# A change to a kernel

A Trainium2 kernel in raw Bass. Each change is traced through the code before it is run; then its result is given, and at the end why.

## The inputs

From the reference program:

~~~python
D_MODEL = 1024
BATCH = 1
SEQ = 256
DEPTH = 2
N_MIXERS = 2
N_REC_LAYERS = (DEPTH + 1) // 2
N_ATT_LAYERS = DEPTH // 2
EPS = 1e-6
D_RNN = D_MODEL
RG_BLOCKS = 4
RG_BW = D_RNN // RG_BLOCKS
CONV_W = 4
RG_C = 8.0
H_ATT = 16
D_QK = 64
D_V = 64
D_LAT = 128
H_IDX = 8
D_IDX = 64
TOPK_MAX = 256
Q_BLOCK = 128
ATT_SCALE = D_QK ** -0.5
IDX_W_SCALE = (H_IDX ** -0.5) * (D_IDX ** -0.5)
ATT_IN_SPLITS = [H_ATT * D_QK,
                 H_ATT * D_QK + D_LAT,
                 H_ATT * D_QK + D_LAT + H_IDX * D_IDX,
                 H_ATT * D_QK + D_LAT + H_IDX * D_IDX + D_IDX]
ATT_IN_DIM = ATT_IN_SPLITS[-1] + H_IDX
NUM_BUCKETS = 32
MAX_DISTANCE = 128
MAX_EXACT = NUM_BUCKETS // 2
D_FF = 4 * D_MODEL
DEPTH_2 = 1
GRID_W = 64
CTX_LEN = 256
D_BRANCH = D_MODEL // 2
NA_HEAD_DIM = 64
NA_HEADS = D_BRANCH // NA_HEAD_DIM
WIN_ROWS = 8
WIN_COLS = 16
Q_COLS = 16
BAND_COLS = min(Q_COLS + WIN_COLS, GRID_W)
SHORT_CONV_W = 3
CONF_CONV_W = 31
N_BRANCH = 3
NEG_INF = -1e30
def setup_inputs(seed=0):
    out = dict(first_inputs(seed))
    for name, value in second_inputs(seed + 1).items():
        if name != "x":
            out[name + "_2"] = value
    return out
def setup_inputs(seed=0):
    import zlib
    import numpy as np
    out = dict(_drawn_inputs(seed))
    spreads = {}
    factors = {'rec_b_a': 8.0,
     'rec_b_x': 8.0,
     'att_kv_norm_g': 7.488,
     'ctx_2': 2.742,
     'q_norm_g_2': 8.0,
     'k_norm_g_2': 8.0,
     'rpb_2': 52.912,
     'conv_conf_b_2': 8.0,
     'ln_conf_g_2': 5.851,
     'ln_conf_b_2': 25.811}
    for name, (base, spread) in spreads.items():
        noise = np.random.default_rng([zlib.crc32(name.encode()), seed]).standard_normal(out[name].shape)
        drawn = base * np.exp(spread * noise) if base else spread * noise
        out[name] = __import__('jax').numpy.asarray(drawn.astype(out[name].dtype))
    for name, factor in factors.items():
        out[name] = (out[name] * factor).astype(out[name].dtype)
    return out
~~~

## The kernel

This version passes the check below. Parts that the changes do not touch are left out, as marked.

~~~python
from contextlib import ExitStack
import numpy as np
import concourse.bass as bass
from concourse import mybir
F32 = mybir.dt.float32
F32R = mybir.dt.float32r
ACT = mybir.ActivationFunctionType
ALU = mybir.AluOpType
P = 128
S = 256
D = 1024
DT = D // P
FF = 4 * D
FT = FF // P
EPS = 1e-6
# ... lines 16 to 18 left out
H1, DH = 16, 64
# ... lines 20 to 27 left out
BT = DB // P
# ... lines 29 to 42 left out
U0 = {}
_u = 0
for _n, _c in STAGES:
    U0[_n] = _u
# ... lines 47 to 52 left out
F0 = {}
_u = 0
for _n, _c in FILLS:
    F0[_n] = _u
# ... lines 57 to 70 left out
class Chain:
# ... lines 72 to 77 left out
    def wait(self, n=None):
        self.eng.wait_ge(self.sem, self.n if n is None else n)
    def link(self, ins):
        self(ins)
        self.wait()
def quads(eng, u0, u1, body):
# ... lines 84 to 91 left out
                body(q, r)
        u += 4 * full
# ... lines 94 to 100 stand in the diff
            return scope.enter_context(nc.sbuf_tensor(name, shape, dt))
        def sem(name):
            return ctx.enter_context(nc.semaphore(name))
# ... lines 104 to 106 left out
        x = sb("x", [P, DT, S])
        xh = sb("xh", [P, 12, S], F32R)
# ... lines 109 to 116 stand in the diff
        rctx = sb("rctx", [P, S])
        sqt = sb("sqt", [P, 2, S])
        acc = sb("acc", [P, 2, S])
        ada = sb("ada", [P, ADA_M, 2])
        ada_pair = sb("ada_pair", [P, 2])
# ... lines 122 to 127 stand in the diff
        hch = sb("hch", [P, DT, S], F32R)
        hcl = sb("hcl", [P, DT, S], F32R)
        with ExitStack() as room5:
# ... lines 131 to 147 stand in the diff
            bc = sb("bc", [P, BT, S], F32, room5)
            cvp = sb("cvp", [P, BT, S + 2], F32, room5)
            bz = sb("bz", [P, BT, S], F32, room5)
            ca = sb("ca", [P, BT, S], F32, room5)
            cg = sb("cg", [P, BT, S], F32, room5)
# ... lines 153 to 158 stand in the diff
            xr = sb("xr", [P, DT, S + CONV_W - 1], F32, room)
            xc = sb("xc", [P, DT, S], F32, room)
# ... lines 161 to 177 left out
        with ExitStack() as room:
# ... lines 179 to 181 left out
            V = sb("V", [P, QB, D], F32, room)
# ... lines 183 to 193 left out
            caus = sb("caus", [P, P + S], F32, room)
# ... lines 195 to 206 left out
        bank = [ctx.enter_context(nc.psum_tensor(f"bank{i}", [P, 512], F32)) for i in range(8)]
        LOGIT = (bank[4], bank[5])
        TURN = bank[6]
        OUTB = bank[7]
        names = """x_loaded cols_loaded consts_loaded rel_loaded w_hi_ready w_lo_ready chunk_used bank_emptied
            act_bank_emptied ada_used ada_summed cond_loaded cond_ready ones_ready x_hi_ready x_lo_ready
            squares_summed sum_in_psum root_ready rstd_ready dve_chain act_chain pool_chain rel_psum rel_table
            rel_stored rel_bias_loaded mask_ready bias_ready bias2_ready k_full v_full kv_emptied gate_ready conv_ready conv_hi conv_lo rg_bank_read lam_parts lam_ready
# ... lines 215 to 222 stand in the diff
        S_ = {n: sem(n) for n in names}
        s_raw = [sem(f"raw_loaded{i}") for i in range(4)]
        s_adaw = [sem(f"ada_loaded{i}") for i in range(2)]
        s_bl = [sem(f"bias_loaded{i}") for i in range(2)]
        def col(name, i=0, n=1):
            return cols[:, C0[name] + i:C0[name] + i + n]
        def wide(ap, n=2):
            return ap.unsqueeze(1).to_broadcast([P, n, S])
        def two(b):
            return b[:, :].rearrange("p (a n) -> p a n", a=2)
        def x5(t):
            return (bb if t < BT else bc)[:, t % BT]
# ... lines 235 to 241 left out
        def _(sp):
            sp.dma_start(x[:], x_in).then_inc(S_["x_loaded"], 16)
            sp.dma_start(cols[:], cols_in).then_inc(S_["cols_loaded"], 16)
# ... lines 245 to 255 left out
        def _(pool):
            ch = Chain(pool, S_["pool_chain"])
# ... lines 258 to 264 stand in the diff
                if i >= 2:
                    pool.wait_ge(S_["ada_used"], i - 1)
                pool.dma_start(ada_raw[:, i % 2], ada_w[i]).then_inc(s_adaw[i % 2], 16)
            def load_ada_beside(q, r, u0):
# ... lines 269 to 271 left out
                elif r % 2:
                    q0, a = u0 // 4 + 1, r // 2
                    pool.wait_ge(S_["ada_used"], q * 2 + (8 + a - 2 * q0 - 1))
                    pool.dma_start(ada_raw[:, a], ada_w[q * 2 + (8 + a - 2 * q0)]).then_inc(s_adaw[a], 16)
            load_ada(0)
# ... lines 277 to 282 stand in the diff
                    pool.wait_ge(S_["sum_in_psum"], k)
                ch.link(G.memset(acc[:], 0.0))
            def add_squares(src, t, dst, last):
                ch.link(G.tensor_tensor(t, src, src, ALU.mult))
                ins = G.tensor_tensor(dst, dst, t, ALU.add)
# ... lines 288 to 291 left out
            def squares_by_pair(src, k, ready, after=None):
                zero_acc(k)
                for j in range(4):
                    ready(j)
                    add_squares(src[:, 2 * j:2 * j + 2], sqt[:], acc[:], j == 3)
                    if after:
                        after(j)
            def squares_by_tile(k, f0, before=None, after=None):
                zero_acc(k)
                for m in range(DT):
                    if before:
                        before(m)
                    pool.wait_ge(S_["bank_emptied"], f0 + m + 1)
# ... lines 305 to 336 left out
            pool.dma_start(caus[:], c_caus).then_inc(S_["wi_loaded"], 16)
            pool.dma_start(relB[:], bass.AP(tensor=rel_scratch.tensor, offset=P - 1,
                                            ap=[[H1 * RLEN - 1, P], [RLEN, H1], [1, S]])).then_inc(S_["rel_bias_loaded"], 16)
            pool.wait_ge(S_["bank_emptied"], F0["lat"] + 1)
            G.tensor_tensor(csq[:], ci[:, 0], ci[:, 0], ALU.mult).then_inc(S_["c_square"], 1)
            squares_by_pair(cx, 3, lambda j: pool.wait_ge(S_["ctx_loaded"], 16))
            pool.wait_ge(S_["rel_bias_loaded"], 16)
            for g in range(NG):
# ... lines 345 to 349 left out
                G.tensor_tensor(bm[:, g % 2].rearrange("p (h k) -> p h k", h=nh), relB[:, 2 * t0 + e:2 * (t0 + nh):2, S - nk:S],
                                am.unsqueeze(1).to_broadcast([P, nh, nk]), ALU.add).then_inc(S_["bias_ready"], 1)
            squares_by_pair(x, 4, lambda j: pool.wait_ge(S_["bank_emptied"], F0["att_out"] + j + 1))
            mlp_squares("1")
            def scale_ctx(m):
                if m == 0:
                    pool.wait_ge(S_["rstd_ready"], 4)
                G.tensor_tensor(cx[:, m], cx[:, m], rctx[:], ALU.mult).then_inc(S_["ctx_scaled"], 1)
# ... lines 358 to 364 stand in the diff
                for qr in range(ROWS):
                    p0 = GRID_W * (qr % 2)
                    pool.dma_start(
                        bl[p0:p0 + GRID_W, h % 2, qr // 2, 0:S].rearrange("p (r c) -> p r c", c=GRID_W),
                        bass.AP(tensor=rpb_in.tensor, offset=(h * RPB_R + 7 - qr) * RPB_C + WIN_COLS - 1,
                                ap=[[H2 * RPB_R * RPB_C - 1, GRID_W], [RPB_C, ROWS], [1, GRID_W]])).then_inc(s_bl[h % 2], 16)
            def mask_bias(h):
                pool.wait_ge(s_bl[h % 2], 64 * (h // 2 + 1))
                G.tensor_tensor(bl[:, h % 2, :, 0:S], bl[:, h % 2, :, 0:S], wide(colm[:]), ALU.add)\
                    .then_inc(S_["bias2_ready"], 1)
            G.memset(bl[:, :, :, S:2 * S], 0.0).then_inc(S_["borders5_ready"], 1)
            load_bias(0)
            load_bias(1)
            G.memset(cvp[:, :, 0:1], 0.0).then_inc(S_["borders5_ready"], 1)
# ... lines 379 to 389 stand in the diff
                load_bias(h)
                mask_bias(h)
            pool.wait_ge(S_["act_bank_emptied"], G0["bz"] + 2)
            ch.link(G.tensor_tensor(bb[:], bb[:], bz[:], ALU.mult))
            pool.wait_ge(S_["short_conv"], BT)
            G.tensor_tensor(bb[:], bb[:], bc[:], ALU.mult).then_inc(S_["yb_ready"], 1)
            pool.wait_ge(S_["outs2_copied"], NG2)
            G.tensor_tensor(oT[:], oT[:], za[:], ALU.mult).then_inc(S_["ya_ready"], 1)
            pool.wait_ge(S_["conf_centred"], 1)
            G.tensor_tensor(ca[:], cu[:], cu[:], ALU.mult).then_inc(S_["conf_squared"], 1)
        @block.tensor
        def _(pe):
            mmul = nc.tensor.matmul
# ... lines 403 to 412 left out
            def gemm(u0, n, f0, rhs, parity=None, banks=(0, 1), s="bank_emptied", first_wait=None, free=None):
                def unit(q, r):
# ... lines 415 to 420 left out
                    for c in range(2):
                        chunk_ready(q, r, c)
                        for k in range(DT):
                            if first_wait is not None and c == 0 and isinstance(q, int) and q * 4 + r == u0:
                                first_wait(k)
                            mm = acc3(b[:, c * S:(c + 1) * S], (2 * r + c) % 4, k * P, *rhs(k), k == 0, k == DT - 1)
                        mm.then_inc(S_["chunk_used"], 1)
                quads(pe, u0, u0 + n, unit)
            def stage(name, rhs, skip=0, n=None, **kw):
                n = NUNITS[name] - skip if n is None else n
                gemm(U0[name] + skip, n, F0[name] + skip, rhs, **kw)
            def xs(k):
# ... lines 433 to 435 left out
            def square_sum(k):
                pe.wait_ge(S_["squares_summed"], k + 1)
                if k:
                    pe.wait_ge(S_["root_ready"], k)
                mmul(TURN[:, 0:S], ones[:], acc[:, 0], start=True, stop=False)
                mmul(TURN[:, 0:S], ones[:], acc[:, 1], start=False, stop=True).then_inc(S_["sum_in_psum"], 1)
# ... lines 442 to 448 left out
            def block_gates(h):
                u = U0[f"w_ax{h}"]
                for i in range(2):
                    chunk_ready(0, 0, 2 * u + i)
                    for e in range(2):
# ... lines 454 to 458 left out
                        for m in range(2):
                            for k in range(2):
                                mm = acc3(bank[2 + b][:, m * S:(m + 1) * S], (2 * u + i) % 4, (e * 4 + m * 2 + k) * P,
# ... lines 462 to 468 left out
            def mlp(name, i, ks):
# ... lines 470 to 474 left out
                def unit(q, r):
# ... lines 476 to 480 left out
                    for c in range(2):
                        chunk_ready(q, r, c)
                        for k in range(8):
# ... lines 484 to 486 left out
                            mm = acc3(b[:, 0:S], (2 * r + c) % 4, k * P, hhi[:, kt], hlo[:, kt], kt == 0, kt == FT - 1)
# ... lines 488 to 502 left out
            for b in range(QB):
                mm = mmul(OUTB[:, 16 + b:17 + b], R[0:1, 0, b * P:(b + 1) * P], ones[0:1, 0:1], start=True, stop=True)
# ... lines 505 to 508 left out
            def dots(g):
# ... lines 510 to 513 left out
                for i in range(2):
                    mm = mmul(LOGIT[g % 2][:, i * nk:(i + 1) * nk], ci[lo:lo + 64, 1 + 2 * j + i, b * P:(b + 1) * P],
# ... lines 516 to 528 left out
            for j in range(DT):
                mm = acc3(bank[j // 2][:, (j % 2) * S:(j % 2 + 1) * S], (2 * u) % 4, j * P, cnh[:], cnl[:], True, True)
# ... lines 531 to 535 left out
            for b in range(QB):
                for hf in range(2):
# ... lines 538 to 543 left out
                    mm = mmul(dst, cnh[:, tok], wl, start=False, stop=True)
                    if 2 * b + hf < 3:
                        mm.then_inc(S_["v_full"], 1)
            mm.then_inc(S_["chunk_used"], 1)
            def logits(g):
# ... lines 549 to 552 left out
                for i in range(nh):
                    lo = 64 * e
                    mm = mmul(dst[:, i * nk:(i + 1) * nk], qT[lo:lo + 64, t0 + i, b * P:(b + 1) * P],
                              kT[lo:lo + 64, t0 + i, 0:nk], start=True, stop=True)
                mm.then_inc(S_["logits_full"], 1)
            def turn(src, depth, ready, copied, done, g):
                pe.wait_ge(S_[ready], g + 1)
# ... lines 560 to 566 stand in the diff
                pe.wait_ge(S_["turned_copied"], g + 1)
                if g:
                    pe.wait_ge(S_["outs_lo"], g)
                for i in range(nh):
                    for kb in range(nk // P):
                        mm = mmul(OUTB[:, i * P:(i + 1) * P], V[:, kb, (t0 + i) * P:(t0 + i + 1) * P],
                                  pT[:, g % 2, i * nk + kb * P:i * nk + (kb + 1) * P],
                                  start=kb == 0, stop=kb == nk // P - 1)
                mm.then_inc(S_["outs_full"], 1)
            pe.wait_ge(S_["consts_loaded"], 16)
# ... lines 577 to 586 left out
                    outs(g - 3)
            pe.wait_ge(S_["outs_lo"], NG)
# ... lines 589 to 594 stand in the diff
                u, f0 = U0[name] + unit, F0[name]
                if unit == 0:
                    pe.wait_ge(S_["bank_emptied"], f0)
                for c in range(2):
                    chunk_ready(0, 0, 2 * u + c)
                    sl = (2 * u + c) % 4
                    for i in range(2):
                        k = 4 * unit + 2 * c + i
                        wh, wl = whi[:, sl, i * 512:(i + 1) * 512], wlo[:, sl, i * 512:(i + 1) * 512]
                        for b in range(QB):
                            tok = slice(b * P, (b + 1) * P)
                            dst = bank[(f0 + b) % 2][:, :]
                            mmul(dst, rh[:, k, tok], wh, start=k == 0, stop=False)
                            mmul(dst, rh[:, k, tok], wl, start=False, stop=False)
# ... lines 609 to 633 stand in the diff
                if g == 0:
                    pe.wait_ge(S_["qk_normed"], 6)
                if g >= 2:
                    pe.wait_ge(S_["logits2_read"], g - 1)
                mmul(dst[:, :], q2[lo:lo + 64, h // 2, b * P:(b + 1) * P], kk[lo:lo + 64, h // 2], start=True, stop=True)\
                    .then_inc(S_["logits2_full"], 1)
            def outs2(g):
# ... lines 641 to 644 left out
                for kb in range(4):
                    mm = mmul(OUTB[:, 0:P], vv[:, kb, (h // 2) * P:(h // 2 + 1) * P], pT2[:, g % 2, kb * P:(kb + 1) * P],
                              start=kb == 0, stop=kb == 3)
                mm.then_inc(S_["outs2_full"], 1)
# ... lines 649 to 670 left out
            for t in range(BT):
                mm = mmul(TURN[:, 0:S], ones[:], cu[:, t], start=t == 0, stop=t == BT - 1)
# ... lines 673 to 676 left out
            for t in range(BT):
                mm = mmul(OUTB[:, 0:S], ones[:], ca[:, t], start=t == 0, stop=t == BT - 1)
            mm.then_inc(S_["conf_var"], 1)
            gemm(U0["gates"] + 7, 5, G0["gates"] + 7, xs, banks=(2, 3), s="act_bank_emptied")
            for i, name in enumerate(("out_a", "out_b", "out_c")):
                pe.wait_ge(S_["ys_lo"], i + 1)
                for j in range(4):
                    emptied(F0[name] + j)
                    C = 2 * U0[name] + j
                    chunk_ready(0, 0, C)
                    for m in range(2):
                        for k in range(BT):
                            mm = acc3(bank[(F0[name] + j) % 2][:, m * S:(m + 1) * S], C % 4, (m * BT + k) * P,
# ... lines 690 to 700 left out
        def _(act):
            A = nc.scalar.activation
            ch = Chain(act, S_["act_chain"])
            def split(q, r):
                for c in range(2):
# ... lines 706 to 709 left out
                    A(whi[:, sl], raw[:, sl], ACT.Copy).then_inc(S_["w_hi_ready"], 1)
# ... lines 711 to 715 left out
            def ahead(u):
                next_split(u // 4, u % 4)
            def x_hi(t, g):
                A(xh[:, t], x[:, t], ACT.Copy, scale=col(g, t)).then_inc(S_["x_hi_ready"], 1)
            def root(k):
                act.wait_ge(S_["sum_in_psum"], k + 1)
                if k:
                    act.wait_ge(S_["rstd_ready"], k)
# ... lines 724 to 730 stand in the diff
            ch.link(A(lamt[:, 0], col("lam", 0, 8), ACT.Abs))
            ch.link(A(lamt[:, 1], lamt[:, 0], ACT.Exp, scale=-1.0))
            A(lamt[:, 2], lamt[:, 1], ACT.Ln, bias=ones[:, 0:1]).then_inc(S_["lam_parts"], 1)
            A(lamt[:, 3], col("lam", 0, 8), ACT.Relu, scale=-1.0).then_inc(S_["lam_parts"], 1)
            ahead(0)
            root(0)
            def conv_hi(j):
                act.wait_ge(S_["conv_ready"], 2 * j + 2)
                A(xch[:, 2 * j:2 * j + 2], xc[:, 2 * j:2 * j + 2], ACT.Copy).then_inc(S_["conv_hi"], 1)
            def gelu(j):
                act.wait_ge(S_["bank_emptied"], F0["gate"] + j + 1)
                A(gate[:, 2 * j:2 * j + 2], gate[:, 2 * j:2 * j + 2], ACT.Gelu_apprx_tanh).then_inc(S_["gate_ready"], 1)
            def sigmoids(h):
                for i, (dst, b) in enumerate(((ra, "b_a"), (iu, "b_x"))):
                    act.wait_ge(S_["chunk_used"], 2 * U0[f"w_ax{h}"] + i + 1)
                    for e in range(4):
                        t = 4 * h + e
                        A(dst[:, t], bank[2 + 2 * i + e // 2][:, (e % 2) * S:(e % 2 + 1) * S], ACT.Sigmoid,
                          bias=col(b, t)).then_inc(S_["rg_bank_read"], 1)
# ... lines 750 to 796 left out
            for j in range(4):
                ahead(U0["rec_out"] + j)
                act.wait_ge(S_["bank_emptied"], F0["rec_out"] + j + 1)
                x_hi(2 * j, "g_mlp0")
                x_hi(2 * j + 1, "g_mlp0")
            def mlp(name, k, g_next, base):
                u0, f0 = U0["up" + name], F0["up" + name]
                def unit(q, r):
                    next_split(q, r)
# ... lines 806 to 812 stand in the diff
                    u = U0["down" + name] + 2 * m
                    ahead(u)
                    ahead(u + 1)
                    act.wait_ge(S_["bank_emptied"], F0["down" + name] + m + 1)
                    if g_next:
                        x_hi(m, g_next)
                    if name == "1":
                        act.wait_ge(S_["ctx_modulated"], m + 1)
                        A(hch[:, m], cx[:, m], ACT.Copy).then_inc(S_["ctx_hi"], 1)
            mlp("0", 1, "g_mix1", 0)
            act.wait_ge(S_["wi_loaded"], 32)
            A(wih[:], wiw[:], ACT.Copy).then_inc(S_["wi_hi"], 1)
# ... lines 825 to 829 left out
            A(crt[:], TURN[:, 0:S], ACT.Sqrt, bias=eps[:], scale=1.0 / LAT).then_inc(S_["c_root"], 1)
# ... lines 831 to 867 left out
            def copy_turned(g):
# ... lines 869 to 871 left out
                A(pT[:, g % 2], TURN[:, :], ACT.Copy).then_inc(S_["turned_copied"], 1)
            for g in range(NG + 3):
# ... lines 874 to 877 left out
                if g >= 3:
# ... lines 879 to 881 left out
                    A(hch[ps, t0:t0 + nh, b * P:(b + 1) * P], OUTB[ps, 0:nh * P].rearrange("p (a n) -> p a n", n=P),
                      ACT.Copy).then_inc(S_["outs_hi"], 1)
            for j in range(4):
                ahead(U0["att_out"] + j)
                act.wait_ge(S_["bank_emptied"], F0["att_out"] + j + 1)
                x_hi(2 * j, "g_mlp1")
# ... lines 888 to 914 stand in the diff
                    act.wait_ge(S_["probs2_turned"], g - 2)
                if g >= 2:
                    act.wait_ge(S_["probs2_ready"], g - 1)
                A(pt2[:, g % 3], lt2[:, g % 2], ACT.Exp, scale=-1.0, bias=nm2[:, g % 2:g % 2 + 1],
                  accum_out=den2[:, g % 2:g % 2 + 1]).then_inc(S_["exp2_ready"], 1)
            def copy_turned2(g):
                act.wait_ge(S_["probs2_turned"], g + 1)
                if g >= 2:
                    act.wait_ge(S_["outs2_full"], g - 1)
                A(pT2[:, g % 2], TURN[:, :], ACT.Copy).then_inc(S_["turned2_copied"], 1)
# ... lines 925 to 982 left out
        def _(dve):
# ... lines 984 to 996 left out
            def ahead(u):
                next_split(u // 4, u % 4)
# ... lines 999 to 1002 left out
            def rstd(k, dst):
                dve.wait_ge(S_["root_ready"], k + 1)
                V_.reciprocal(dst, rt[:]).then_inc(S_["rstd_ready"], 1)
                dve.wait_ge(S_["rstd_ready"], k + 1)
# ... lines 1007 to 1025 left out
            def conv(j):
                for k in range(CONV_W):
                    for t in (2 * j, 2 * j + 1):
# ... lines 1029 to 1031 left out
                        else:
                            ins = V_.scalar_tensor_tensor(xc[:, t], xr[:, t, k:k + S], wk, xc[:, t], ALU.mult, ALU.add)
# ... lines 1034 to 1043 left out
            def h5_lo(t):
                dve.wait_ge(S_["h5_hi"], t + 1)
                V_.tensor_tensor(xl[:, t], x5(t), xh[:, t].bitcast(F32), ALU.subtract).then_inc(S_["h5_lo"], 1)
# ... lines 1047 to 1149 left out
            def mlp(name, i, k, g_next, base):
# ... lines 1151 to 1171 left out
                for m in range(DT):
# ... lines 1173 to 1178 left out
                    if name == "1":
                        dve.wait_ge(S_["ctx_scaled"], m + 1)
                        V_.tensor_scalar(cx[:, m], cx[:, m], gs[:, m, 1:2], ada[:, m, 1:2], ALU.mult, ALU.add)\
                            .then_inc(S_["ctx_modulated"], 1)
                        if m:
                            ctx_lo(m - 1)
                    ahead(u + 1)
                    if name == "0" and len(ADA_DOWN[m]) > 1:
# ... lines 1187 to 1192 stand in the diff
                    ctx_lo(DT - 1)
            mlp("0", 0, 1, "g_mix1", 16)
            dve.wait_ge(S_["ada_used"], ADA_M)
            ch.link(V_.tensor_tensor(ada[:, 0:2 * DT], ada[:, 0:2 * DT],
                                     col("b_ada", 0, 2 * DT).unsqueeze(2).to_broadcast([P, 2 * DT, 2]), ALU.add))
            ch(V_.tensor_tensor(ada[:, 2 * DT:, 0], ada[:, 2 * DT:, 0], col("b_ada", 2 * DT, DT), ALU.add))
            ch.link(V_.tensor_scalar(gs[:], ada[:, DT:2 * DT], 1.0, None, ALU.add))
# ... lines 1200 to 1218 left out
            def scores(g):
# ... lines 1220 to 1222 left out
                for i in range(2):
                    h = 2 * (2 * (g % 4 // 2) + i) + g % 2
                    prev = (caus[:, 0:P] if b == 0 else caus[:, P:P + S]) if h == 0 else dst
                    ins = V_.scalar_tensor_tensor(dst, rl[:, g % 2, i * n:(i + 1) * n], wi[:, b, h:h + 1], prev,
# ... lines 1227 to 1276 left out
            def outs_lo(g):
# ... lines 1278 to 1280 left out
                ins = V_.tensor_tensor(hcl[ps, t, tok], OUTB[ps, 0:nh * P].rearrange("p (a n) -> p a n", n=P),
# ... lines 1282 to 1295 left out
                x_lo(2 * j, "g_mlp1", 24 + 2 * j + 1)
                x_lo(2 * j + 1, "g_mlp1", 24 + 2 * j + 2)
# ... lines 1298 to 1325 stand in the diff
                full(U0[name] + 1)
                for b in range(QB):
                    emptied(V_.tensor_copy(vv[:, a + b], bank[(F0[name] + b) % 2][:, :]))
            copy_values("cv", 2)
            for i in range(2):
                ahead(U0["k"] + i)
# ... lines 1332 to 1354 stand in the diff
                    dve.wait_ge(S_["exp2_ready"], g - 1)
                h, b = g // 2, g % 2
                dve.wait_ge(S_["bias2_ready"], h + 1)
                V_.tensor_tensor_reduce(lt2[:, g % 2], LOGIT[g % 2][:, :], bl[:, h % 2, b], -1.0, 3e38, ALU.add,
                                        ALU.min, nm2[:, g % 2:g % 2 + 1]).then_inc(S_["logits2_read"], 1)
            def norm_probs2(g):
                dve.wait_ge(S_["exp2_ready"], g + 1)
                ch.link(V_.reciprocal(rden2[:, g % 2:g % 2 + 1], den2[:, g % 2:g % 2 + 1]))
                V_.tensor_scalar(pt2[:, g % 3], pt2[:, g % 3], rden2[:, g % 2:g % 2 + 1], None, ALU.mult)\
                    .then_inc(S_["probs2_ready"], 1)
# ... lines 1365 to 1372 left out
            def conf_taps(n):
                for _ in range(min(n, len(taps))):
# ... lines 1375 to 1380 left out
                    else:
                        ins = V_.scalar_tensor_tensor(cu[:, t], up[:, t, k:k + S], wk, cu[:, t], ALU.mult, ALU.add)
# ... lines 1383 to 1386 left out
            for name in ("cg", "za", "cz", "bb", "bc", "bv", "bz"):
                for i in range(2):
# ... lines 1389 to 1395 left out
                    if name == "bv":
                        full(u)
                        if i == 0:
                            dve.wait_ge(S_["borders5_ready"], 5)
                            dve.wait_ge(S_["bank_emptied"], F0["bc"] + 2)
                        emptied(V_.tensor_tensor(cvp[:, t2, 1:S + 1], bc[:, t2], two(bank[(F0[name] + i) % 2]), ALU.mult))
# ... lines 1402 to 1404 left out
                    if name == "za" and i == 0:
# ... lines 1406 to 1412 stand in the diff
            dve.wait_ge(S_["bank_emptied"], F0["bv"] + 2)
            for k in range(SC_W):
                for t in range(BT):
                    wk = col("short_w", k * BT + t)
# ... lines 1417 to 1419 left out
                    ins = V_.scalar_tensor_tensor(bc[:, t], cvp[:, t, k:k + S], wk, bc[:, t], ALU.mult, ALU.add)
# ... lines 1421 to 1459 left out
            for i, name in enumerate(("out_a", "out_b", "out_c")):
                for j in range(4):
# ... lines 1462 to 1472 left out
                    ins = V_.tensor_tensor(dst, dst, g, ALU.add)
# ... lines 1474 to 1492 left out
def bucket(dist):
    import math
    n = np.maximum(dist, 0)
    nf = np.maximum(n, 1).astype(np.float32)
    large = 16 + (np.log(nf / np.float32(16)) / np.float32(math.log(128 / 16)) * np.float32(16)).astype(np.int32)
# ... lines 1498 to 1511 stand in the diff
def lay_weights(i):
    g = {}
    w_in = i["rec_w_in"][0]
    g["xr"], gate = tiles(w_in[:, D:]), tiles(w_in[:, :D])
# ... lines 1516 to 1545 left out
def lay_cols(i):
# ... lines 1547 to 1549 left out
    parts = {"g_mix0": i["norm_mix_g"][0], "g_mlp0": i["norm_mlp_g"][0], "g_mix1": i["norm_mix_g"][1],
# ... lines 1551 to 1553 left out
             "q_g": np.tile(i["q_norm_g_2"][0], 2), "k_g": np.tile(i["k_norm_g_2"][0], 2),
             "short_w": i["conv_short_w_2"][0], "conf_w": i["conv_conf_w_2"][0], "conf_b": i["conv_conf_b_2"][0],
             "ln_g": i["ln_conf_g_2"][0], "ln_b": i["ln_conf_b_2"][0]}
    return np.ascontiguousarray(np.concatenate([c(parts[n]) for n, _ in COLS], 1))
def by_feature(a):
    return np.ascontiguousarray(np.asarray(a).reshape(S, DT, P).transpose(2, 1, 0))
def kernel(**inputs):
# ... lines 1561 to 1567 stand in the diff
        "weights": lay_weights(i), "ada_w": np.ascontiguousarray(ada), "x_in": by_feature(i["x"][0]),
        "ctx_in": by_feature(i["ctx_2"][0]),
# ... lines 1570 to 1576 stand in the diff
    scratch = nc.dram_tensor("rel_scratch", (P, H1, RLEN), F32, kind="Internal").ap()
    out = nc.dram_tensor("out", (P, DT, S), F32, kind="ExternalOutput").ap()
    build(nc, *args, scratch, out)
    r = run(nc, [arrays], core_ids=[0])
    return np.ascontiguousarray(r.results[0]["out"].transpose(2, 1, 0).reshape(1, S, D))
~~~

## The check

Each version is built for the chip and then run in the instruction-level simulator with its race detector on. The run must end, and the outputs must be finite and agree with the reference within bounds. A version can fail by a data race, a semaphore race, a deadlock, NaN or inf, wrong values, a read of memory that it has not written, or a refusal by the build. The simulator fills memory that was never written with NaN and refuses most reads of bytes that still belong to an earlier tile.

## Change 1, to the kernel above

~~~diff
--- before.py
+++ after.py
@@ -94,7 +94,7 @@
     while u < u1:
         body(u // 4, u % 4)
         u += 1
-def build(nc, w, ada_w, x_in, ctx_in, cond_in, cols_in, wi_in, relb_in, rpb_in, c_sq, c_caus, c_oh, c_col,
+def build(nc, w, ada_w, x_in, ctx_in, cond_in, cols_in, wi_in, relb_in, rpb_in, c_ident, c_caus, c_oh, c_grp, c_grpT, c_col,
           rel_scratch, out):
     with ExitStack() as ctx:
         def sb(name, shape, dt=F32, scope=ctx):
@@ -109,8 +109,7 @@
         xl = sb("xl", [P, 12, S], F32R)
         cols = sb("cols", [P, NCOLS])
         ones = sb("ones", [P, P])
-        sq2 = sb("sq2", [P, 2, P])
-        ident, halves = sq2[:, 0], sq2[:, 1]
+        ident = sb("ident", [P, P])
         eps = sb("eps", [P, 1])
         rt = sb("rt", [P, S])
         R = sb("R", [P, 2, S])
@@ -122,6 +121,10 @@
         gs = sb("gs", [P, DT, 2])
         ada_prod = sb("ada_prod", [P, D])
         qg8 = sb("qg8", [P, 1])
+        eps2 = sb("eps2", [P, 1])
+        gfs = sb("gfs", [P, DT])
+        gf2 = sb("gf2", [P, DT])
+        h5_sq, h5_acc, h5_rt, h5_r = (ada_prod[:, i * S:(i + 1) * S] for i in range(4))
         with ExitStack() as room:
             ada_raw = sb("ada_raw", [P, 2, D], F32, room)
             cond = sb("cond", [P, 2, D], F32, room)
@@ -131,17 +134,19 @@
             with ExitStack() as room:
                 q2 = sb("q2", [P, BT, S], F32, room)
                 kk = sb("kk", [P, BT, 2 * S], F32, room)
-                rq = sb("rq", [P, 2, 2, S], F32, room)
                 bl = sb("bl", [P, 2, 2, 2 * S], F32, room)
             gt = sb("gt", [P, 3 * DT, S], F32, room5)
             vv = sb("vv", [P, 4, DB], F32, room5)
             colm = sb("colm", [P, S], F32, room5)
+            grp = sb("grp", [P, 12, 24], F32, room5)
             lt2 = sb("lt2", [P, 2, 512], F32, room5)
             pt2 = sb("pt2", [P, 3, 512], F32, room5)
             pT2 = sb("pT2", [P, 2, 512], F32, room5)
             nm2 = sb("nm2", [P, 2], F32, room5)
             den2 = sb("den2", [P, 2], F32, room5)
             rden2 = sb("rden2", [P, 2], F32, room5)
+            with ExitStack() as room:
+                grpT = sb("grpT", [24, 12, P], F32, room)
             oT = sb("oT", [P, BT, S], F32, room5)
             za = sb("za", [P, BT, S], F32, room5)
             bb = sb("bb", [P, BT, S], F32, room5)
@@ -153,6 +158,7 @@
             up = sb("up", [P, BT, S + CC_W - 1], F32, room5)
             cu = sb("cu", [P, BT, S], F32, room5)
             cz = sb("cz", [P, BT, S], F32, room5)
+        rq, rqi = rctx[0:24], ada_prod[0:24, 0:S]
         merged = vv[:].rearrange("p a (b n) -> p (a b) n", b=2)
         qsq = (cu, cz, bz)
         with ExitStack() as room:
@@ -215,8 +221,8 @@
             decay_ready a2_ready ixc_ready one_minus_a2 rg_scale y_ready y_hi y_lo h_hi h_square h_lo wi_loaded wi_hi wi_lo
             wi_psum c_square c_sum c_root c_normed c_hi c_lo dots_full dots_relu dots_used logits_full logits_read
             exp_ready probs_ready probs_turned turned_copied outs_full outs_hi outs_lo ctx_loaded ctx_scaled
-            ctx_modulated ctx_hi ctx_lo x1_ready x1_scaled h5_ready h5_hi h5_lo consts5_loaded qk_squared qk_sums
-            qk_root qk_normed logits2_full logits2_read exp2_ready probs2_ready probs2_turned
+            ctx_modulated ctx_hi ctx_lo h5_squares h5_sum h5_root h5_ready h5_hi h5_lo consts5_loaded qk_squared qk_sums
+            qk_root qk_rstd qk_spread qk_normed logits2_full logits2_read exp2_ready probs2_ready probs2_turned
             turned2_copied outs2_full outs2_copied conf_in conf_conv conf_sum conf_centred conf_squared conf_var
             conf_root conf_normed conf_act cv_ready short_conv yb_ready ya_ready yc_ready ys_hi ys_lo merged_ready
             merged_hi merged_lo out_ready out_stored borders_ready borders5_ready""".split()
@@ -258,7 +264,7 @@
             G = nc.gpsimd
             pool.dma_start(reloh[:], c_oh).then_inc(S_["rel_loaded"], 16)
             pool.dma_start(relb[:], relb_in).then_inc(S_["rel_loaded"], 16)
-            pool.dma_start(sq2[:], c_sq).then_inc(S_["consts_loaded"], 16)
+            pool.dma_start(ident[:], c_ident).then_inc(S_["consts_loaded"], 16)
             pool.dma_start(cond[:], bass.AP(tensor=cond_in.tensor, offset=0, ap=[[0, P], [1, 2 * D]]))\
                 .then_inc(S_["cond_loaded"], 16)
             def load_ada(i):
@@ -277,6 +283,7 @@
             load_ada(1)
             G.memset(ones[:], 1.0).then_inc(S_["ones_ready"], 1)
             G.memset(eps[:], EPS).then_inc(S_["ones_ready"], 1)
+            G.memset(eps2[:], EPS * EPS).then_inc(S_["ones_ready"], 1)
             G.memset(xr[:, :, 0:CONV_W - 1], 0.0).then_inc(S_["borders_ready"], 1)
             def zero_acc(k):
                 if k:
@@ -358,7 +365,8 @@
             squares_by_tile(5, F0["down1"], scale_ctx)
             pool.wait_ge(S_["ctx_modulated"], DT)
             pool.wait_ge(S_["ctx_lo"], DT)
-            pool.dma_start(colm[:], c_col).then_inc(S_["consts5_loaded"], 16)
+            for dst, src in ((colm[:], c_col), (grp[:], c_grp), (grpT[:], c_grpT)):
+                pool.dma_start(dst, src).then_inc(S_["consts5_loaded"], 16)
             def load_bias(h):
                 if h >= 2:
                     pool.wait_ge(S_["logits2_read"], 2 * (h - 1))
@@ -379,11 +387,10 @@
             G.memset(cvp[:, :, S + 1:S + 2], 0.0).then_inc(S_["borders5_ready"], 1)
             G.memset(up[:, :, 0:CC_W // 2], 0.0).then_inc(S_["borders5_ready"], 1)
             G.memset(up[:, :, S + CC_W // 2:], 0.0).then_inc(S_["borders5_ready"], 1)
-            squares_by_pair(x, 6, lambda j: pool.wait_ge(S_["x1_ready"], 2 * j + 2))
             for i, (src, name) in enumerate(((kk[:, :, S:2 * S], "ck"), (kk[:, :, 0:S], "k"), (q2[:], "q2"))):
                 pool.wait_ge(S_["bank_emptied"], F0[name] + 2)
                 G.tensor_tensor(qsq[i][:], src, src, ALU.mult).then_inc(S_["qk_squared"], 1)
-            pool.wait_ge(S_["consts5_loaded"], 16)
+            pool.wait_ge(S_["consts5_loaded"], 48)
             mask_bias(0)
             mask_bias(1)
             for h in range(2, H2):
@@ -560,7 +567,7 @@
                 if g:
                     pe.wait_ge(S_[copied], g)
                 for i in range(4):
-                    mm = nc.tensor.transpose(TURN[:, i * P:(i + 1) * P], src[:, g % depth, i * P:(i + 1) * P], ident)
+                    mm = nc.tensor.transpose(TURN[:, i * P:(i + 1) * P], src[:, g % depth, i * P:(i + 1) * P], ident[:])
                 mm.then_inc(S_[done], 1)
             def outs(g):
                 b, t0, nh, e, nk = GROUPS[g]
@@ -589,6 +596,8 @@
             stage("att_out", hcs)
             mlp("1", 1, 4)
             stage("ck", hcs, n=1, first_wait=lambda k: pe.wait_ge(S_["ctx_lo"], k + 1))
+            pe.wait_ge(S_["h5_squares"], DT)
+            mmul(OUTB[:, 0:S], ones[:], h5_acc, start=True, stop=True).then_inc(S_["h5_sum"], 1)
             square_sum(5)
             stage("ck", hcs, skip=1)
             def values(name, rh, rlo, unit):
@@ -609,25 +618,26 @@
                             mm = mmul(dst, rlo[:, k, tok], wh, start=False, stop=k == DT - 1)
                     mm.then_inc(S_["chunk_used"], 1)
             values("cv", hch, hcl, 0)
-            square_sum(6)
             values("cv", hch, hcl, 1)
             stage("k", xs, first_wait=lambda k: pe.wait_ge(S_["h5_lo"], k + 1))
             values("v", xh, xl, 0)
             values("v", xh, xl, 1)
             stage("q2", xs)
-            def head_sums(i):
-                pe.wait_ge(S_["qk_squared"], i // 2 + 1)
+            pe.wait_ge(S_["consts5_loaded"], 48)
+            for j in range(12):
+                if j % 4 == 0:
+                    pe.wait_ge(S_["qk_squared"], j // 4 + 1)
+                mm = mmul(OUTB[0:24, 0:S], grp[:, j], qsq[j // 4][:, j % 4], start=j == 0, stop=j == 11)
+            mm.then_inc(S_["qk_sums"], 1)
+            stage("ca", xs, n=1)
+            pe.wait_ge(S_["qk_rstd"], 1)
+            for i in range(6):
                 if i >= 2:
-                    pe.wait_ge(S_["qk_root"], i - 1)
+                    pe.wait_ge(S_["qk_normed"], i - 1)
                 for e in range(2):
-                    mm = mmul(bank[2 + i % 2][:, e * S:(e + 1) * S], halves, qsq[i // 2][:, 2 * (i % 2) + e],
-                              start=True, stop=True)
-                mm.then_inc(S_["qk_sums"], 1)
-            for i in range(4):
-                head_sums(i)
-            stage("ca", xs, n=1)
-            head_sums(4)
-            head_sums(5)
+                    dst = bank[2 + i % 2][:, e * S:(e + 1) * S]
+                    mm = mmul(dst, grpT[:, 2 * i + e], rqi, start=True, stop=True)
+                mm.then_inc(S_["qk_spread"], 1)
             def logits2(g):
                 h, b = g // 2, g % 2
                 dst, lo = LOGIT[g % 2], 64 * (h % 2)
@@ -724,7 +734,7 @@
                 A(rt[:], TURN[:, 0:S], ACT.Sqrt, bias=eps[:], scale=1.0 / D).then_inc(S_["root_ready"], 1)
             act.wait_ge(S_["cols_loaded"], 16)
             act.wait_ge(S_["x_loaded"], 16)
-            act.wait_ge(S_["ones_ready"], 2)
+            act.wait_ge(S_["ones_ready"], 3)
             for t in range(DT):
                 x_hi(t, "g_mix0")
             split(0, 0)
@@ -806,7 +816,7 @@
                     if isinstance(q, int) and q * 4 + r == u0:
                         root(k)
                     act.wait_ge(S_["bank_emptied"], q * 4 + (r + 1 - u0 + f0))
-                    act.wait_ge(S_["ones_ready"], 2)
+                    act.wait_ge(S_["ones_ready"], 3)
                     A(hhi[:, bass.ds(q * 8 + 2 * (r - u0), 2)], tq[:, r % 2], ACT.Square).then_inc(S_["h_hi"], 1)
                 quads(act, u0, u0 + NUNITS["up" + name], unit)
                 for m in range(DT):
@@ -888,27 +898,27 @@
                 x_hi(2 * j + 1, "g_mlp1")
             mlp("1", 4, None, 0)
             ahead(U0["ck"])
+            act.wait_ge(S_["h5_sum"], 1)
+            A(h5_rt, OUTB[:, 0:S], ACT.Sqrt, bias=eps2[:], scale=1.0 / D).then_inc(S_["h5_root"], 1)
             root(5)
-            ahead(U0["ck"] + 1)
-            ahead(U0["cv"])
-            root(6)
-            for t in range(DT):
+            def h5_hi(t):
                 act.wait_ge(S_["h5_ready"], t + 1)
                 A(xh[:, t], x5(t), ACT.Copy).then_inc(S_["h5_hi"], 1)
+            ahead(U0["ck"] + 1)
+            for t in range(3):
+                h5_hi(t)
+            ahead(U0["cv"])
+            for t in range(3, 6):
+                h5_hi(t)
             ahead(U0["cv"] + 1)
+            for t in range(6, DT):
+                h5_hi(t)
             for name in ("k", "v", "q2"):
                 for i in range(2):
                     ahead(U0[name] + i)
-            def head_roots(i):
-                act.wait_ge(S_["qk_sums"], i + 1)
-                if i >= 2:
-                    act.wait_ge(S_["qk_normed"], i - 1)
-                A(rq[:, i % 2], two(bank[2 + i % 2]), ACT.Sqrt, bias=eps[:], scale=1.0 / 64).then_inc(S_["qk_root"], 1)
-            for i in range(4):
-                head_roots(i)
+            act.wait_ge(S_["qk_sums"], 1)
+            A(rq, OUTB[0:24, 0:S], ACT.Sqrt, bias=eps[0:24], scale=1.0 / 64).then_inc(S_["qk_root"], 1)
             ahead(U0["ca"])
-            head_roots(4)
-            head_roots(5)
             def softmax2(g):
                 act.wait_ge(S_["logits2_read"], g + 1)
                 if g >= 3:
@@ -1187,6 +1197,9 @@
                         ada_tile(ADA_DOWN[m][1])
                     full(u + 1)
                     emptied(V_.tensor_tensor(x[:, m], bank[(F0["down" + name] + m) % 2][:, 0:S], x[:, m], ALU.add))
+                    if name == "1":
+                        dve.wait_ge(S_["bank_emptied"], F0["down1"] + m + 1)
+                        norm_squares(m)
                 if g_next:
                     x_lo(DT - 1, g_next, base + DT)
                 if name == "1":
@@ -1298,28 +1311,41 @@
             def ctx_lo(m):
                 dve.wait_ge(S_["ctx_hi"], m + 1)
                 V_.tensor_tensor(hcl[:, m], cx[:, m], hch[:, m].bitcast(F32), ALU.subtract).then_inc(S_["ctx_lo"], 1)
+            def norm_squares(m):
+                dst = h5_sq if m else h5_acc
+                ins = V_.scalar_tensor_tensor(dst, x[:, m], gf2[:, m:m + 1], x[:, m], ALU.mult, ALU.mult)
+                if m:
+                    ch.link(ins)
+                    dve.wait_ge(S_["h5_squares"], m)
+                    ins = V_.tensor_tensor(h5_acc, h5_acc, h5_sq, ALU.add)
+                ins.then_inc(S_["h5_squares"], 1)
+            ch.link(V_.tensor_tensor(gfs[:], gs[:, :, 0], col("g_final", 0, DT), ALU.mult))
+            ch.link(V_.tensor_tensor(gf2[:], col("g_final", 0, DT), col("g_final", 0, DT), ALU.mult))
+            ch.link(V_.tensor_scalar(gf2[:], gf2[:], EPS, None, ALU.add))
             mlp("1", 1, 4, None, 0)
             ahead(U0["ck"])
-            rstd(5, R[:, 0])
-            for t in range(DT):
-                V_.scalar_tensor_tensor(x[:, t], x[:, t], col("g_final", t), R[:, 0], ALU.mult, ALU.mult)\
-                    .then_inc(S_["x1_ready"], 1)
             def copy_out(name, j, dst):
                 full(U0[name] + j)
                 emptied(V_.tensor_copy(dst, two(bank[(F0[name] + j) % 2])))
-            copy_out("ck", 0, kk[:, 0:2, S:2 * S])
-            ahead(U0["ck"] + 1)
-            copy_out("ck", 1, kk[:, 2:4, S:2 * S])
-            ahead(U0["cv"])
-            rstd(6, R[:, 1])
-            dve.wait_ge(S_["x1_ready"], DT)
-            for t in range(DT):
+            def h5(t):
                 if t == 0:
-                    dve.wait_ge(S_["consts5_loaded"], 16)
-                ch.link(V_.scalar_tensor_tensor(x5(t), x[:, t], gs[:, t, 0:1], R[:, 1], ALU.mult, ALU.mult))
+                    dve.wait_ge(S_["h5_root"], 1)
+                    ch.link(V_.reciprocal(h5_r, h5_rt))
+                    dve.wait_ge(S_["consts5_loaded"], 48)
+                ch.link(V_.scalar_tensor_tensor(x5(t), x[:, t], gfs[:, t:t + 1], h5_r, ALU.mult, ALU.mult))
                 V_.tensor_scalar(x5(t), x5(t), ada[:, t, 0:1], None, ALU.add).then_inc(S_["h5_ready"], 1)
                 if t:
                     h5_lo(t - 1)
+            for t in range(3):
+                h5(t)
+            copy_out("ck", 0, kk[:, 0:2, S:2 * S])
+            ahead(U0["ck"] + 1)
+            for t in range(3, 6):
+                h5(t)
+            copy_out("ck", 1, kk[:, 2:4, S:2 * S])
+            ahead(U0["cv"])
+            for t in range(6, DT):
+                h5(t)
             h5_lo(DT - 1)
             ahead(U0["cv"] + 1)
             def copy_values(name, a):
@@ -1332,23 +1358,24 @@
                 copy_out("k", i, kk[:, 2 * i:2 * i + 2, 0:S])
             for i in range(2):
                 ahead(U0["v"] + i)
+            rstd(5, R[:, 0])
+            for t in range(DT):
+                V_.scalar_tensor_tensor(x[:, t], x[:, t], col("g_final", t), R[:, 0], ALU.mult, ALU.mult)
             copy_values("v", 0)
             for i in range(2):
                 ahead(U0["q2"] + i)
                 copy_out("q2", i, q2[:, 2 * i:2 * i + 2])
-            def head_norms(i):
-                dve.wait_ge(S_["qk_root"], i + 1)
-                ch.link(V_.reciprocal(rq[:, i % 2], rq[:, i % 2]))
+            ahead(U0["ca"])
+            dve.wait_ge(S_["qk_root"], 1)
+            V_.reciprocal(rqi, rq).then_inc(S_["qk_rstd"], 1)
+            copy_out("ca", 0, ca[:, 0:2])
+            for i in range(6):
+                dve.wait_ge(S_["qk_spread"], i + 1)
                 e = 2 * (i % 2)
                 dst = (kk[:, e:e + 2, S:2 * S], kk[:, e:e + 2, 0:S], q2[:, e:e + 2])[i // 2]
                 g = qg8[:] if i >= 4 else col("k_g")
-                V_.scalar_tensor_tensor(dst, dst, g, rq[:, i % 2], ALU.mult, ALU.mult).then_inc(S_["qk_normed"], 1)
-            for i in range(4):
-                head_norms(i)
-            ahead(U0["ca"])
-            copy_out("ca", 0, ca[:, 0:2])
-            head_norms(4)
-            head_norms(5)
+                V_.scalar_tensor_tensor(dst, dst, g, two(bank[2 + i % 2]), ALU.mult, ALU.mult)\
+                    .then_inc(S_["qk_normed"], 1)
             def read_logits2(g):
                 dve.wait_ge(S_["logits2_full"], g + 1)
                 if g >= 2:
@@ -1406,7 +1433,7 @@
                         dve.wait_ge(S_["act_bank_emptied"], G0["cg"] + 2)
                         dve.wait_ge(S_["bank_emptied"], F0["ca"] + 2)
                         dve.wait_ge(S_["borders5_ready"], 5)
-                        dve.wait_ge(S_["qk_sums"], 2)
+                        dve.wait_ge(S_["qk_sums"], 1)
                         ch.link(V_.tensor_tensor(up[:, :, CC_W // 2:CC_W // 2 + S], ca[:], cg[:], ALU.mult))
                     if u >= U0["za"]:
                         conf_taps(8)
@@ -1498,14 +1525,17 @@
     return np.where(n < 16, n, np.minimum(large, NB - 1))
 def constants():
     ar = np.arange
-    sq = np.stack([np.eye(P), np.kron(np.eye(2), np.ones((DH, DH)))], 1).astype(np.float32)
+    grp = np.zeros((P, 12, 24), np.float32)
+    for j in range(12):
+        grp[0:64, j, 2 * j] = 1
+        grp[64:, j, 2 * j + 1] = 1
     caus = np.concatenate([np.where(ar(P)[None] <= ar(P)[:, None], 0, MASKED),
                            np.where(ar(S)[None] <= P + ar(P)[:, None], 0, MASKED)], 1).astype(np.float32)
     oh = (bucket(S - 1 - ar(RLEN))[None] == ar(NB)[:, None]).astype(np.float32)
     qc, kc = ar(P)[:, None] % GRID_W, ar(S)[None] % GRID_W
     start = np.clip(qc - WIN_COLS // 2, 0, GRID_W - WIN_COLS)
     colm = np.where((kc >= start) & (kc < start + WIN_COLS), 0, MASKED).astype(np.float32)
-    return sq, caus, oh, colm
+    return np.eye(P, dtype=np.float32), caus, oh, grp, np.ascontiguousarray(grp.transpose(2, 1, 0)), colm
 def tiles(a, m=None):
     K, N = a.shape
     return a.reshape(K // P, P, N // S, 2, P).transpose(2, 1, 3, 0, 4).reshape(N // S, P, -1)
@@ -1561,7 +1591,7 @@
     import concourse.bacc as bacc
     from concourse.bass_utils import run_bass_kernel_spmd as run
     i = {k: np.asarray(v) for k, v in inputs.items()}
-    sq, caus, oh, colm = constants()
+    ident, caus, oh, grp, grpT, colm = constants()
     wi0 = D + LAT + 512 + 64
     ada = i["w_ada_2"][0].T.reshape(ADA_M, P, D)[ADA_ORDER]
     arrays = {
@@ -1570,7 +1600,7 @@
         "cond_in": np.stack([i["c_2"][0], i["c_ctx_2"]]), "cols_in": lay_cols(i),
         "wi_in": np.ascontiguousarray(i["att_w_in"][0][:, wi0:].reshape(DT, P, H_IDX).transpose(1, 0, 2)),
         "relb_in": np.ascontiguousarray(i["rel_bias"]), "rpb_in": np.tile(i["rpb_2"], (GRID_W, 1, 1, 1)),
-        "c_sq": sq, "c_caus": caus, "c_oh": oh, "c_col": colm,
+        "c_ident": ident, "c_caus": caus, "c_oh": oh, "c_grp": grp, "c_grpT": grpT, "c_col": colm,
     }
     nc = bacc.Bacc("TRN2", target_bir_lowering=False, num_devices=1)
     args = [nc.dram_tensor(k, v.shape, F32, kind="ExternalInput").ap() for k, v in arrays.items()]
~~~

### Trace

1. Hunks in order.
- `build` takes `c_ident`, `c_grp`, `c_grpT` instead of `c_sq`; `sq2` becomes `ident`.
- New `eps2`, `gfs`, `gf2`; four [P,256] views of `ada_prod`: `h5_sq`, `h5_acc`, `h5_rt`, `h5_r`.
- The old `rq` goes; `grp` and `grpT` are added, `grpT` in a closed nested room; `rq`, `rqi` become views of `rctx` and `ada_prod`.
- Semaphores: `x1_*` out; `h5_squares`, `h5_sum`, `h5_root`, `qk_rstd`, `qk_spread` in.
- Pool: `eps2` memset, three constant DMAs, `squares_by_pair(x, 6, ...)` removed, consts wait 48.
- PE: sum into OUTB, 24-row head sums, spreads into banks 2/3.
- ACT: `h5_root`, split `h5_hi` groups, one head root.
- DVE: `norm_squares`, `gfs`/`gf2`, `h5` groups, late scaling of `x`, norms reading PSUM.
- Host constants and arrays.

2. Algebra. The old chain was x1 = x·g·r with r = 1/sqrt(mean x² + eps), then r6 = 1/sqrt(mean x1² + eps). The product r·r6 is 1/sqrt(mean(x²g²) + eps·mean(x²) + eps²). `gf2` holds g² + EPS, `eps2` holds EPS², and ACT applies `scale=1.0 / D`. `gfs` is gs·g. The factors agree.

3. `norm_squares`. m=0: the wait for `bank_emptied` F0+1 covers the `x[:, 0]` add; `h5_acc` is written; count 1. m=1: `h5_sq` is linked, the wait for 1 covers `h5_acc`, then the add makes 2. m=7 ends at 8. Is `h5_sq` rewritten while the previous add reads it? The next `dve.wait_ge(S_["bank_emptied"], ...)` is met by an `x` add issued after that add on a strict FIFO engine, so the read is over. The vector page's warning on same-engine read-after-write is met by each link.

4. PE sum. `pe.wait_ge(S_["h5_squares"], DT)` is met by 8 increments. OUTB's last attention readers are covered by `pe.wait_ge(S_["outs_lo"], NG)`; its `outs_hi` reader feeds the attention output projection. The output is [128,256] fp32, half a bank. OUTB is next written by head sums, which need `qk_squared`, hence the k copies, `h5_lo`, `h5_hi`, `h5_ready`, and so `h5_root`, ACT's read.

5. Can the regrouped DVE/ACT order lock? Reading `ahead(u)` as preparing unit u+1 (the body of `next_split`, which it calls, is left out):
- DVE `ahead(ck)` pairs with ACT `ahead(ck)`. PE runs ck unit 0, then the h5 sum and `square_sum(5)`; ACT does both roots. Pool's sixth sum does not need DVE's h5.
- DVE h5(0..2) needs `h5_hi` for 0 and 1. ACT reaches them after `ahead(ck+1)`, whose slots are freed by ck unit 0, already run.
- DVE copies ck 0, does `ahead(ck+1)`, then h5(3). h5(4) needs hi(3), behind ACT `ahead(cv)`; that wants ck unit 1 used, whose low half came from DVE `ahead(ck)`.
- h5(7) needs hi(6), behind ACT `ahead(cv+1)`, which wants cv unit 0. PE's `pe.wait_ge(S_["bank_emptied"], f0)` there needs both ck copies, and both precede h5(6).
No cycle appears.

6. Is `x5(t)` written over live data, now that it is earlier? The DVE waits `consts5_loaded` 48. Pool issues those DMAs after `ctx_modulated` 8 and `ctx_lo` 8, and `ctx_lo(7)` follows the last down1 evacuation, so PE's down1 reads are over. The same chain protects the DMA destinations `grp` and `grpT`. Three DMAs give 48; all waiters want the full count, as the DMA page requires. `xh` rewrites also sit behind `h5_sum`, after the earlier PE reads.

7. `x` scaling moved into the v stage. h5 must read the raw `x`; all eight h5 calls precede it on DVE. Pool's sum 5 concerns the same unscaled x and has finished once `rstd(5, R[:, 0])` passes. The scaling has no increment; the removed wait `x1_ready` DT guarded reads. Later DVE waits on later DVE instructions, such as the linked `up` product, complete after it. The exact final reader is left out.

8. Head sums. `grp[:, j]` is [128,24], moving operand [128,256], output OUTB[0:24]. For j=0 rows 0,1 receive the two halves; j=5 rows 10,11; j=11 rows 22,23. Only j=0 starts, so the other rows gain zeros. Waits at j=0,4,8 are `qk_squared` 1,2,3. ACT reads 24 partitions into `rctx`, whose Pool readers ended with `ctx_scaled`. The reciprocal into `rqi` overwrites `h5_sq`, last used by DVE itself.

9. Head lock? PE needs Pool's q2 square, which needs both q2 copies, issued before DVE's `ahead(ca)`. That step may need ACT's `ahead(ca)`, which follows the head root; ACT waits only for `qk_sums`. PE runs ca unit 0 before asking for `qk_rstd`, and DVE produces it before `copy_out("ca", 0, ...)`. The order closes.

10. Spreads. For i=0 `grpT` indices 0,1; i=3 indices 6,7 (k tiles 2,3); i=5 indices 10,11 (q2 tiles 2,3). This matches `dst`. K=24 with both operands at partition 0. At i=2 the wait is `qk_normed` 1, bank 2's first reader. DVE reads one PSUM tensor and one SBUF tensor, within the one-PSUM-input rule. The two starts in one bank clear bits only, and nothing accumulates there afterwards.

11. Could banks 2/3 be rewritten during DVE's last norms? `logits2(0)` waits `qk_normed` 6. The loop placing it against the cg stage is left out, so its position is not settled; the old ACT root reads needed a guard in the same place, but that alone proves nothing.

12. `grpT` (6144 B) lies under `oT` (4096 B) and half of `za`. Both are written after PE stages issued behind the spreads; matmuls complete in order. The cu reuse waits `qk_sums` 1, now covering all twelve reads.

13. Space: room5 gains 1152 B for `grp`; q2+kk+bl is 20480 B under `gt`'s 24576. Outside, -512 B plus 68 B or so. The total cannot be formed. Host order ident, caus, oh, grp, grpT, col matches the signature. `ones_ready` rises to 3 before `eps2` use.

14. Weighing: no printed line yields a fault. The riskiest new access is DVE's PSUM read of banks 2/3, closed for reuse among spreads by `pe.wait_ge(S_["qk_normed"], i - 1)`. The remaining doubts are the left-out cg placement and the space total. The forecast is a pass.

Verdict before the run: it passes the check (chance of passing: 82 in 100).

### Result

The version passed the check.

## Why change 1 passed

A near version failed with a data race:

~~~text
RaceCondition: Single-core race (core 0)
WRITE(vv) without proper synchronization with prior op WRITE(bl) which is Pool instruction #177, but this WRITE is only synchronized with Pool instructions through #173.
Prior Instruction I-532 :  PL Memset out=[dt.float32@bl_set+256:[[2048, 128], [512, 4], [1, 256]]] mode=Const constant=0  update:S[borders5_ready]++1
Current Instruction I-9622 : DVE TensorCopy wait:S[chunk_used]>=196 out=[dt.float32@vv_set:[[2048, 128], [1, 512]]] in=[dt.float32@bank1_set:[[512, 128], [1, 512]]]  update:S[bank_emptied]++1
~~~

From that version to this one:

~~~diff
--- before.py
+++ after.py
@@ -135,10 +135,9 @@
                 q2 = sb("q2", [P, BT, S], F32, room)
                 kk = sb("kk", [P, BT, 2 * S], F32, room)
-                grpT = sb("grpT", [24, 12, P], F32, room)
                 bl = sb("bl", [P, 2, 2, 2 * S], F32, room)
-            grp = sb("grp", [P, 12, 24], F32, room5)
             gt = sb("gt", [P, 3 * DT, S], F32, room5)
             vv = sb("vv", [P, 4, DB], F32, room5)
             colm = sb("colm", [P, S], F32, room5)
+            grp = sb("grp", [P, 12, 24], F32, room5)
             lt2 = sb("lt2", [P, 2, 512], F32, room5)
             pt2 = sb("pt2", [P, 3, 512], F32, room5)
@@ -147,4 +146,6 @@
             den2 = sb("den2", [P, 2], F32, room5)
             rden2 = sb("rden2", [P, 2], F32, room5)
+            with ExitStack() as room:
+                grpT = sb("grpT", [24, 12, P], F32, room)
             oT = sb("oT", [P, BT, S], F32, room5)
             za = sb("za", [P, BT, S], F32, room5)
~~~

The easiest place to break was the stacked layout: `q2`, `kk` and `bl` sit in a nested room that closes before `gt` and `vv` are allocated, so later tensors reuse those bytes.

Passing version, per partition: `q2` 4096 B, `kk` 8192 B, `bl` 8192 B, end 20480. `gt = sb("gt", [P, 3 * DT, S], F32, room5)` takes 24576 B, so `vv` starts past `bl`.

Near version: `grpT` adds 6144 B before `bl`, which then spans 18432 to 26624. `grp` (1152 B) and `gt` put `vv` at 25728, so 896 B of `bl` lie under `vv`. They belong to the last 1024 B zeroed by `G.memset(bl[:, :, :, S:2 * S], 0.0)`. The message pairs that Memset with the DVE TensorCopy into the start of `vv`, ordered behind Pool only through #173, while the Memset is #177.

The message supplies the rule: two writes to shared bytes need an ordering between them. The code supplies the overlap. Moving `grpT` into its own room under `oT` and `za`, and `grp` after `colm`, removes it: `gt` alone covers the nested room. Even an ordered copy would overwrite bias that `read_logits2` still needs.

The trace in hindsight. The forecast was right. Step 13 holds the deciding sum: 20480 B of `q2`, `kk` and `bl` under 24576 B of `gt`, though it does not say that `vv` is what this protects. Step 12 covers the new home of `grpT`: 6144 B over `oT` and half of `za`. Step 5 rested on a reading of `ahead`, whose `next_split` is left out, step 11 on the left-out place of the cg stage, and step 13 left the space total open. The pass settles these three for the build and simulator only; a chip run is not run.

To carry over. When a tensor is added inside a nested allocation room, sum the room's bytes against the tensors allocated after it closes, and check that each overlapped pair is ordered and that the earlier data is dead.
